# A change to a kernel

A Trainium2 kernel in Tile. Each change is traced through the code before it is run; then its result is given, and at the end why.

## The reference

~~~python
import jax, jax.numpy as jnp
from jax import lax
import numpy as np
D_MODEL = 2048
BATCH = 1
SEQ = 256
DEPTH = 1
CHUNK = 64
HEAD_DIM = 128
MIX_WIDTH = D_MODEL
N_HEADS_FOX = MIX_WIDTH // (2 * HEAD_DIM)
N_HEADS_SB = MIX_WIDTH // (2 * HEAD_DIM)
WIDTH_FOX = N_HEADS_FOX * HEAD_DIM
WIDTH_SB = N_HEADS_SB * HEAD_DIM
IN_COLS = 3 * WIDTH_FOX + N_HEADS_FOX + 3 * WIDTH_SB
D_FF = ((8 * D_MODEL // 3 + 255) // 256) * 256
CONV_WIDTH = 3
Q_BLOCK = 128
EPS = 1e-6
kernel_name = "fox_stickbreak_hybrid_convffn"
def rms_norm(x, g):
    x32 = x.astype(jnp.float32)
    y = x32 * lax.rsqrt(jnp.mean(x32 * x32, axis=-1, keepdims=True) + EPS)
    return (y * g.astype(jnp.float32)).astype(x.dtype)
def to_heads(t, n_heads):
    b, s, _ = t.shape
    return t.reshape(b, s, n_heads, HEAD_DIM).transpose(0, 2, 1, 3)
def from_heads(t):
    b, h, s, d = t.shape
    return t.transpose(0, 2, 1, 3).reshape(b, s, h * d)
def to_blocks(t):
    b, h, s = t.shape[:3]
    nb = s // Q_BLOCK
    t = t.reshape((b, h, nb, Q_BLOCK) + t.shape[3:])
    return jnp.moveaxis(t, 2, 0)
def from_blocks(t):
    nb, b, h, qb, d = t.shape
    return jnp.moveaxis(t, 0, 2).reshape(b, h, nb * qb, d)
def forgetting_attention(q, k, v, c):
    s_len = k.shape[2]
    scale = HEAD_DIM ** -0.5
    k_pos = jnp.arange(s_len)
    k32 = k.astype(jnp.float32)
    c32 = c.astype(jnp.float32)
    def block(args):
        qi, ci, bi = args
        logits = jnp.einsum('bhqd,bhkd->bhqk', qi.astype(jnp.float32), k32) * scale
        logits = logits + ci[..., None] - c32[:, :, None, :]
        q_pos = bi * Q_BLOCK + jnp.arange(Q_BLOCK)
        mask = k_pos[None, :] <= q_pos[:, None]
        logits = jnp.where(mask, logits, -jnp.inf)
        p = jax.nn.softmax(logits, axis=-1)
        return jnp.einsum('bhqk,bhkd->bhqd', p.astype(v.dtype), v)
    nb = s_len // Q_BLOCK
    out = lax.map(block, (to_blocks(q), to_blocks(c32), jnp.arange(nb)))
    return from_blocks(out)
def stick_breaking_attention(q, k, v):
    s_len = k.shape[2]
    scale = HEAD_DIM ** -0.5
    k_pos = jnp.arange(s_len)
    k32 = k.astype(jnp.float32)
    def block(args):
        qi, bi = args
        z = jnp.einsum('bhqd,bhkd->bhqk', qi.astype(jnp.float32), k32) * scale
        q_pos = bi * Q_BLOCK + jnp.arange(Q_BLOCK)
        mask = k_pos[None, :] < q_pos[:, None]
        log_beta = jax.nn.log_sigmoid(z)
        log_one_minus = jnp.where(mask, log_beta - z, 0.0)
        key_axis = log_one_minus.ndim - 1
        suffix = lax.cumsum(log_one_minus, axis=key_axis, reverse=True) - log_one_minus
        weights = jnp.where(mask, jnp.exp(log_beta + suffix), 0.0)
        return jnp.einsum('bhqk,bhkd->bhqd', weights.astype(v.dtype), v)
    nb = s_len // Q_BLOCK
    out = lax.map(block, (to_blocks(q), jnp.arange(nb)))
    return from_blocks(out)
def hybrid_mixer(h, w_in_l, b_forget_l, q_norm_l, k_norm_l, out_norm_fox_l, out_norm_sb_l, w_out_l):
    proj = h @ w_in_l
    splits = [WIDTH_FOX, 2 * WIDTH_FOX, 3 * WIDTH_FOX, 3 * WIDTH_FOX + N_HEADS_FOX,
              3 * WIDTH_FOX + N_HEADS_FOX + WIDTH_SB, 3 * WIDTH_FOX + N_HEADS_FOX + 2 * WIDTH_SB]
    qa, ka, va, fa, qb, kb, vb = jnp.split(proj, splits, axis=-1)
    qa = rms_norm(to_heads(qa, N_HEADS_FOX), q_norm_l)
    ka = rms_norm(to_heads(ka, N_HEADS_FOX), k_norm_l)
    log_f = jax.nn.log_sigmoid((fa + b_forget_l).astype(jnp.float32))
    c = jnp.cumsum(log_f, axis=1).transpose(0, 2, 1)
    out_a = forgetting_attention(qa, ka, to_heads(va, N_HEADS_FOX), c)
    out_b = stick_breaking_attention(to_heads(qb, N_HEADS_SB), to_heads(kb, N_HEADS_SB),
                                     to_heads(vb, N_HEADS_SB))
    merged = jnp.concatenate([rms_norm(from_heads(out_a), out_norm_fox_l),
                              rms_norm(from_heads(out_b), out_norm_sb_l)], axis=-1)
    return merged @ w_out_l
def conv_ffn(h, w_up_l, conv_w_l, conv_b_l, w_down_l):
    u = h @ w_up_l
    c = u.shape[-1]
    u = lax.conv_general_dilated(
        u, conv_w_l[:, None, :].astype(u.dtype), window_strides=(1,),
        padding=[(CONV_WIDTH - 1, 0)], dimension_numbers=('NWC', 'WIO', 'NWC'),
        feature_group_count=c) + conv_b_l
    gate, val = jnp.split(u, 2, axis=-1)
    return (jax.nn.silu(gate) * val) @ w_down_l
def setup_inputs(seed: int = 0) -> dict:
    key = jax.random.key(seed)
    ks = jax.random.split(key, 14)
    nrm = jax.random.normal
    f32 = jnp.float32
    return {
        "x": nrm(ks[0], (BATCH, SEQ, D_MODEL), f32),
        "attn_norm": 1.0 + 0.02 * nrm(ks[1], (DEPTH, D_MODEL), f32),
        "w_in": nrm(ks[2], (DEPTH, D_MODEL, IN_COLS), f32) * D_MODEL ** -0.5,
        "b_forget": 3.0 + 0.5 * nrm(ks[3], (DEPTH, N_HEADS_FOX), f32),
        "q_norm": 1.0 + 0.02 * nrm(ks[4], (DEPTH, HEAD_DIM), f32),
        "k_norm": 1.0 + 0.02 * nrm(ks[5], (DEPTH, HEAD_DIM), f32),
        "out_norm_fox": 1.0 + 0.02 * nrm(ks[6], (DEPTH, WIDTH_FOX), f32),
        "out_norm_sb": 1.0 + 0.02 * nrm(ks[7], (DEPTH, WIDTH_SB), f32),
        "w_out": nrm(ks[8], (DEPTH, MIX_WIDTH, D_MODEL), f32) * MIX_WIDTH ** -0.5,
        "ffn_norm": 1.0 + 0.02 * nrm(ks[9], (DEPTH, D_MODEL), f32),
        "w_up": nrm(ks[10], (DEPTH, D_MODEL, 2 * D_FF), f32) * D_MODEL ** -0.5,
        "conv_w": nrm(ks[11], (DEPTH, CONV_WIDTH, 2 * D_FF), f32) * CONV_WIDTH ** -0.5,
        "conv_b": 0.02 * nrm(ks[12], (DEPTH, 2 * D_FF), f32),
        "w_down": nrm(ks[13], (DEPTH, D_FF, D_MODEL), f32) * D_FF ** -0.5,
    }
def reference(x, attn_norm, w_in, b_forget, q_norm, k_norm, out_norm_fox, out_norm_sb,
              w_out, ffn_norm, w_up, conv_w, conv_b, w_down):
    for layer in range(DEPTH):
        h = rms_norm(x, attn_norm[layer])
        x = x + hybrid_mixer(h, w_in[layer], b_forget[layer], q_norm[layer], k_norm[layer],
                             out_norm_fox[layer], out_norm_sb[layer], w_out[layer])
        h = rms_norm(x, ffn_norm[layer])
        x = x + conv_ffn(h, w_up[layer], conv_w[layer], conv_b[layer], w_down[layer])
    return x
_drawn_inputs = setup_inputs
def setup_inputs(seed=0):
    import zlib
    import numpy as np
    out = dict(_drawn_inputs(seed))
    spreads = {}
    factors = {'q_norm': 6.291,
     'k_norm': 5.396,
     'out_norm_fox': 5.074,
     'out_norm_sb': 5.313,
     'ffn_norm': 4.844,
     'conv_b': 5.169}
    for name, (base, spread) in spreads.items():
        noise = np.random.default_rng([zlib.crc32(name.encode()), seed]).standard_normal(out[name].shape)
        drawn = base * np.exp(spread * noise) if base else spread * noise
        out[name] = __import__('jax').numpy.asarray(drawn.astype(out[name].dtype))
    for name, factor in factors.items():
        out[name] = (out[name] * factor).astype(out[name].dtype)
    return out
~~~

## The kernel

This version passes the check below. Parts that the changes do not touch are left out, as marked.

~~~python
from collections import deque
from contextlib import ExitStack, nullcontext
import concourse.bass as bass
import concourse.tile as tile
from concourse import mybir
from concourse._compat import with_exitstack
F32 = mybir.dt.float32
F32R = mybir.dt.float32r
AF = mybir.ActivationFunctionType
ALU = mybir.AluOpType
AX = mybir.AxisListType
P = 128
D = 2048
S = 256
NT = S // P
KT = D // P
HD = 128
NH = 8
WF = NH * HD
IN_COLS = 6 * WF + NH
DFF = 5632
NFT = DFF // P
EPS = 1e-6
BIG = -1.0e30
QSCALE = HD ** -0.5
C_ID, C_TRI, C_ONE = (P * i for i in range(3))
C_MF = 3 * P
C_MS, C_NTRI, C_NONE = (C_MF + P * i for i in range(1, 4))
C_COLS = C_MF + 4 * P
AHEAD = 200
WINDOW = 2
FFN_PARTS = [(max(f, 0), f + 8) for f in range(-4, NFT - 4, 8)]
# ... lines 33 to 52 left out
):
# ... lines 54 to 58 left out
    const = ctx.enter_context(tc.tile_pool(name="const", bufs=1))
    big = ctx.enter_context(tc.tile_pool(name="big", bufs=1))
    small = ctx.enter_context(tc.tile_pool(name="small", bufs=4))
    psa = ctx.enter_context(tc.tile_pool(name="psa", bufs=2, space=bass.MemoryType.PSUM))
    psb = ctx.enter_context(tc.tile_pool(name="psb", bufs=2, space=bass.MemoryType.PSUM))
    def f32(t):
        return t.bitcast(F32)
    NC2 = 2 * NFT
    cs = const.tile([P, C_MF], F32, name="cs")
    prow = const.tile([50, P], F32, name="prow")
    bf = const.tile([P, NH], F32, name="bf")
    x2 = big.tile([P, NT, D], F32, name="x2", tag="x2")
    xt = [x2[:, t, :] for t in range(NT)]
    xp = xf.rearrange("(t p) d -> p t d", p=P)
    def load_x(k, n):
        nc.sync.dma_start(x2[:, :, k * P : (k + n) * P], xp[:, :, k * P : (k + n) * P])
# ... lines 75 to 77 left out
    def load_parameters(masks):
        r0 = KT
        for src, n in (
            (ffn_norm, KT), (out_norm_fox, NH), (out_norm_sb, NH), (q_norm, 1), (k_norm, 1)
        ):
            nc.sync.dma_start(prow[r0 : r0 + n, :], src[0].rearrange("(n p) -> n p", p=P))
            r0 += n
        nc.sync.dma_start(cs[:, P:], cst[:, P:C_MF])
        nc.sync.dma_start(masks, cst[:, C_MF:])
        nc.sync.dma_start(bf, b_forget.to_broadcast([P, NH]))
    def rsqrt(out_, ss, scale, n):
        a = small.tile([P, n], F32, name="rs_a", tag=f"rs_a{n}")
        y = small.tile([P, n], F32, name="rs_y", tag=f"rs_y{n}")
        u = small.tile([P, n], F32, name="rs_u", tag=f"rs_u{n}")
        dve.tensor_scalar(a, ss, scale, EPS, op0=ALU.mult, op1=ALU.add)
        act.activation(y, a, AF.Ln)
        act.activation(y, y, AF.Exp, scale=-0.5)
        dve.tensor_tensor(u, a, y, op=ALU.mult)
        dve.tensor_tensor(u, u, y, op=ALU.mult)
        dve.tensor_scalar(u, u, -0.5, 1.5, op0=ALU.mult, op1=ALU.add)
        dve.tensor_tensor(out_, y, u, op=ALU.mult)
    pcol = const.tile([P, 50], F32, name="pcol")
    ga = const.tile([P, KT], F32, name="ga")
# ... lines 101 to 103 left out
    def columns(dst, rows, n):
        pp = psb.tile([P, 512], F32, name="pp", tag="t")
        nc.tensor.transpose(pp[:, :n], rows, ident[:n, :n])
        dve.tensor_copy(dst, pp[:, :n])
    hT = big.tile([P, KT, 2, S], F32R, name="hT")
    def transposed_split(k, g, n=2):
        ps = psb.tile([P, 2, S], F32, name="ps_x", tag="t")
# ... lines 111 to 124 left out
    def sums_of_squares(ss, c, tiles=range(NT)):
        for t in tiles:
            junk = late.tile([P, 512], F32, name="junk", tag="raw", bufs=4)
            act.activation(junk, xt[t][:, c * 512 : (c + 1) * 512], AF.Square, accum_out=ss[:, t, c : c + 1])
    def token_factors(ss, n, diagonal=True):
        rstd = const.tile([P, NT], F32, name=f"rstd{n}")
        ssum = small.tile([P, NT], F32, name="ssum", tag="ssum")
        dve.tensor_reduce(ssum, ss, axis=AX.X, op=ALU.add)
        rsqrt(rstd, ssum, 1.0 / D, NT)
        dg = []
        for t in range(NT if diagonal else 0):
            dg.append(small.tile([P, P], F32, name="dg", tag="dg", bufs=2))
            dve.tensor_scalar(dg[t], ident, rstd[:, t : t + 1], None, op0=ALU.mult)
        return rstd, dg
    def in_every_partition(dg, n, pool):
        R = pool.tile([P, S], F32, name=f"R{n}")
        pr = psb.tile([P, S], F32, name="pr", tag="t")
        for t in range(NT):
            nc.tensor.matmul(pr[:, t * P : (t + 1) * P], ones, dg[t], start=t == 0, stop=t == NT - 1)
        dve.tensor_copy(R, pr)
        return R
    waiting = deque()
    def step():
        for g in list(waiting)[:WINDOW]:
            if next(g, g) is g:
                waiting.remove(g)
    def finish():
        while waiting:
            step()
    def load(src):
        raw = wraw.tile([P, 2048], F32, name="w_raw", tag="w_raw")
        a, b = src.shape[1:]
        nc.sync.dma_start(raw[:, : a * b].rearrange("p (a b) -> p a b", a=a), src)
        return raw
    def split(raw, a, b):
        hi = whi.tile([P, 2048], F32R, name="w_hi", tag="w_hi")
        lo = wlo.tile([P, 2048], F32R, name="w_lo", tag="w_lo")
        n = a * b
        act.copy(hi[:, :n], raw[:, :n])
        dve.tensor_tensor(lo[:, :n], raw[:, :n], f32(hi[:, :n]), op=ALU.subtract)
        return (
            hi[:, :n].rearrange("p (a b) -> p a b", a=a),
            lo[:, :n].rearrange("p (a b) -> p a b", a=a),
        )
    def weights(src, a, b):
        with tc.high_priority(offset=AHEAD):
            return split(load(src), a, b)
    def rows_of(w, k0, n, c0, cols):
        return w[k0 * P : (k0 + n) * P, c0 : c0 + cols].rearrange("(k p) c -> p k c", p=P)
    def in_three(accs, parts, n, lhs, starts, stops, more=False):
        hi, lo = parts
        order = [(i, l, hi) for i in range(n) for l in range(2)] + [(i, 0, lo) for i in range(n)]
        for j, (i, l, r) in enumerate(order):
            for t, o in enumerate(accs):
                nc.tensor.matmul(
                    o, lhs(i, l, t), r[:, i, :], start=starts and j == 0,
                    stop=stops and j == 3 * n - 1, skip_group_check=more,
                )
    def of_half(h, part, t):
        return h[:, part, t * P : (t + 1) * P]
    def token_major(lhs, w, k0, nk, c0, cols):
        acc = psa.tile([P, NT, 512], F32, name="acc", tag="acc")
        for k in range(0, nk, 4):
            parts = weights(rows_of(w, k0 + k, 4, c0, cols), 4, cols)
            in_three(
                [acc[:, t, :cols] for t in range(NT)], parts, 4,
                lambda i, part, t: of_half(lhs(k + i), part, t), k == 0, k + 4 == nk,
            )
            step()
        return acc
    def from_features(acc, parts, kh, n=8):
# ... lines 196 to 211 left out
    def feature_major(w, c0, pool, tag):
        acc = pool.tile([P, 2, 512], F32, name="pu", tag=tag)
        for kh in range(2):
            from_features(acc, weights(rows_of(w, 8 * kh, 8, c0, 2 * P), 8, 2 * P), kh)
            step()
        return acc
    def summed(pool, acc, tag, **kw):
        t2 = pool.tile([P, 2, S], F32, name="t2", tag=tag, **kw)
        with tc.high_priority(offset=2 * AHEAD):
            act.copy(t2, acc[:, :, S:])
            dve.tensor_tensor(t2, acc[:, :, :S], t2, op=ALU.add)
        return t2
    with ExitStack() as actx:
        at = actx.enter_context(tc.tile_pool(name="at", bufs=1))
        pss = actx.enter_context(tc.tile_pool(name="pss", bufs=2, space=bass.MemoryType.PSUM))
        tmp = actx.enter_context(tc.tile_pool(name="tmp", bufs=2))
        wraw = actx.enter_context(tc.tile_pool(name="wraw", bufs=3))
        whi = actx.enter_context(tc.tile_pool(name="whi", bufs=2))
        wlo = actx.enter_context(tc.tile_pool(name="wlo", bufs=2))
        late = actx.enter_context(tc.tile_pool(name="late", bufs=1))
        def project(c0, cols):
            return token_major(lambda k: hT[:, k], wi, 0, KT, c0, cols)
        def scaled(dst, ps, t):
            act.activation(dst, ps, AF.Identity, scale=rstd1[:, t : t + 1])
        def to_heads(dst, rows, t, scale):
            ps = psb.tile([P, 4, P], F32, name="ps_h", tag="t")
            for h in range(4):
                nc.tensor.transpose(ps[:, h, :], rows[:, h * HD : (h + 1) * HD], ident)
            full, hi, lo = dst[t]
            for o in (full, hi):
                if o is not None:
                    act.activation(o, ps, AF.Identity, scale=scale)
            if lo is not None:
                dve.scalar_tensor_tensor(lo, ps, scale, f32(hi), op0=ALU.mult, op1=ALU.subtract)
        def fox_rows(acc, dst, g, steps=2):
            rows = []
            for t in range(NT):
                raw = late.tile([P, 512], F32, name="raw", tag="raw", bufs=4)
                scaled(raw, acc[:, t, :], t)
                rows.append(raw)
            for t in range(NT):
                raw = rows[t]
                r3 = raw.rearrange("p (h d) -> p h d", h=4)
                sq = late.tile([P, 512], F32, name="sq", tag="raw", bufs=4)
                dve.tensor_tensor(sq, raw, raw, op=ALU.mult)
                ss = small.tile([P, 4], F32, name="ss", tag="ss")
                dve.tensor_reduce(ss, sq.rearrange("p (h d) -> p h d", h=4), axis=AX.X, op=ALU.add)
                r = small.tile([P, 4], F32, name="r", tag="r")
                rsqrt(r, ss, 1.0 / HD, 4)
# ... lines 261 to 266 left out
        oT = [late.tile([P, 2, S], F32R, name=f"oT{h}") for h in range(NH)]
        vA_low = late.tile([P, WF], F32R, name="vA_low", tag="two_heads")
        done = []
        ssq = [late.tile([P, S], F32, name=f"ssq{i}") for i in range(2)]
        def attended(po, h, g, group):
            if len(done) == NH:
                two = late.tile([P, 2, 2, S], F32R, name="oT89", tag="two_heads")
                oT.extend([two[:, 0], two[:, 1]])
                oT.extend(late.tile([P, 2, S], F32R, name=f"oT{i}") for i in range(NH + 2, 2 * NH - 4))
# ... lines 276 to 280 left out
            dve.scalar_tensor_tensor(
                o[:, 1, :], po, g[:, h : h + 1], f32(o[:, 0, :]), op0=ALU.mult, op1=ALU.subtract
            )
            if h == 0:
                act.activation(ssq[group], po, AF.Square)
            else:
                sq = tmp.tile([P, S], F32, name="osq", tag="t1", bufs=3)
                act.activation(sq, po, AF.Square)
                dve.tensor_tensor(ssq[group], ssq[group], sq, op=ALU.add)
        zeros = at.tile([P, S], mybir.dt.bfloat16, name="zeros")
        dve.memset(zeros, 0.0)
# ... lines 292 to 296 left out
        idle = pss.tile([P, S], F32, name="idle", tag="s")
        def keep_busy(n):
            for _ in range(n):
                nc.tensor.matmul(idle, zeros[:, :P], zeros, start=True, stop=True)
        ss1 = const.tile([P, NT, 4], F32, name="ss1")
        def opening():
            acc = psa.tile([P, NT, 512], F32, name="acc", tag="acc")
            pairs = [[(0, 1), (1, 1)]] + [[(0, 2)]] * 7
            raws, parts = [], []
            def load_w(c, which=None, queue=nc.sync):
                if c == len(raws):
                    raw = wraw.tile([P, 2048], F32, name="w_raw", tag="w_raw")
                    raws.extend([raw[:, :1024], raw[:, 1024:]])
                for i, n in [(which, 1)] if which is not None else [(0, 2)]:
                    queue.dma_start(
                        raws[c][:, i * 512 : (i + n) * 512].rearrange("p (a b) -> p a b", a=n),
                        rows_of(wi, 2 * c + i, n, 0, 512),
                    )
            def split_w(c):
                hi = whi.tile([P, 2048], F32R, name="w_hi", tag="w_hi")
                lo = wlo.tile([P, 2048], F32R, name="w_lo", tag="w_lo")
                parts.append([t[:, :1024].rearrange("p (a b) -> p a b", a=2) for t in (hi, lo)])
                for i, n in pairs[c]:
                    cols = slice(i * 512, (i + n) * 512)
                    if c == i == 0:
                        dve.tensor_copy(hi[:, cols], raws[c][:, cols])
                        for k in range(2):
                            transposed_split(k, ga, 1)
                    else:
                        act.copy(hi[:, cols], raws[c][:, cols])
                    dve.tensor_tensor(
                        lo[:, cols], raws[c][:, cols], f32(hi[:, cols]), op=ALU.subtract
                    )
            def multiply(c, i, n, high):
                hi, lo = (p[:, i : i + n] for p in parts[c])
                order = [(j, l, hi) for j in range(n) for l in range(2)] if high else [(j, 0, lo) for j in range(n)]
                for m, (j, l, r) in enumerate(order):
                    for t in range(NT):
                        nc.tensor.matmul(
                            acc[:, t, :], of_half(hT[:, 2 * c + i + j], l, t), r[:, j, :],
                            start=high and c == i == m == 0, stop=not high and c == 7 and m == n - 1,
                        )
            load_x(0, 2)
# ... lines 340 to 357 left out
            def behind(c):
                transposed_split(2 * c + 2, ga)
                split_w(c + 1)
            multiply(0, 0, 1, True)
            multiply(0, 1, 1, True)
            behind(0)
            sums_of_squares(ss1, 0, [0])
            multiply(0, 0, 1, False)
            multiply(0, 1, 1, False)
            for c in range(1, 8):
                if c < 7:
                    behind(c)
                sums_of_squares(ss1, c // 2, [c % 2])
                if c == 2:
                    load_w(6)
                    load_w(7)
                multiply(c, 0, 2, True)
                multiply(c, 0, 2, False)
            return acc
        with tc.high_priority(offset=AHEAD), tc.manual_schedule(
# ... lines 378 to 380 left out
        masks = late.tile([P, 4 * P], F32, name="masks", tag="raw", bufs=4)
        load_parameters(masks)
        rstd1, _ = token_factors(ss1, 1, diagonal=False)
        columns(pcol, prow, 50)
        masksR = at.tile([P, 4 * P], F32R, name="masksR")
# ... lines 386 to 391 left out
        gq = const.tile([P, 1], F32, name="gq")
        dve.tensor_scalar(gq, g_q, QSCALE, None, op0=ALU.mult)
        low = big.tile([P, 2, 16 * P], F32R, name="low", tag="x2")
        scored = []
        def of_four(t):
            return t.rearrange("p (h s) -> p h s", h=4)
        def full_tile(name):
            return at.tile([P, 4, P], F32, name=name, tag="full", bufs=4)
        def high_tile(name):
            return at.tile([P, 4, S], F32R, name=name, tag="high", bufs=2)
        def fox_queries(half):
            hi, lo = (of_four(low[:, half, 4 * P * i : 4 * P * (i + 1)]) for i in range(2))
            return (full_tile(f"qA{half}"), None, None), (None, hi, lo)
        def fox_keys(half):
            hi, lo = high_tile(f"kA{half}"), of_four(low[:, half, 8 * P :])
            return (full_tile(f"kA{half}_0"), hi[:, :, :P], lo[:, :, :P]), (None, hi[:, :, P:], lo[:, :, P:]), (hi, lo)
        def of_parts(o, a, b, start, stop):
            for i, (j, k) in enumerate(((0, 0), (0, 1), (1, 0))):
                nc.tensor.matmul(o, a[j], b[k], start=start and i == 0, stop=stop and i == 2)
        qT0 = fox_queries(0)
        waiting.append(fox_rows(acc_q0, qT0, gq, 4))
        step()
        vA = (at.tile([P, WF], F32R, name="vA"), vA_low, at.tile([P, WF], F32, name="vA_t1"))
        def values(dst, acc):
            hi, lo, rest = dst
            scaled(hi, acc[:, 0, :], 0)
            scaled(rest, acc[:, 1, :], 1)
            dve.scalar_tensor_tensor(
                lo, acc[:, 0, :], rstd1[:, 0:1], f32(hi), op0=ALU.mult, op1=ALU.subtract
            )
        lf = at.tile([P, NT, NH], F32, name="lf")
        for j in range(3):
            acc = project(2 * WF + 344 * j, 344)
            n = 344 if j < 2 else 336
            for t in range(NT):
                if j == 2:
                    dve.scalar_tensor_tensor(
                        lf[:, t, :], acc[:, t, 336:344], rstd1[:, t : t + 1], bf,
                        op0=ALU.mult, op1=ALU.add,
                    )
            values([v[:, 344 * j : 344 * j + n] for v in vA], acc[:, :, :n])
        c_of = at.tile([P, NT, NH], F32, name="c_of")
        minus_c = [at.tile([P, 4, S], F32, name=f"minus_c{i}", tag=f"minus_c{i}") for i in range(2)]
        dram = actx.enter_context(tc.tile_pool(name="dram", bufs=1, space=bass.MemoryType.DRAM))
        c_rows = dram.tile([NH, S], F32, name="c_rows")
        def gates():
            la = tmp.tile([P, NT, NH], F32, name="la", tag="la")
            act.activation(la, lf, AF.Abs)
            act.activation(la, la, AF.Exp, scale=-1.0)
            act.activation(la, la, AF.Ln, bias=1.0)
            dve.scalar_tensor_tensor(lf, lf, 0.0, la, op0=ALU.min, op1=ALU.subtract)
            yield
            pc = psb.tile([P, NT, NH], F32, name="pc", tag="t")
            nc.tensor.matmul(pc[:, 0, :], tri, lf[:, 0, :], start=True, stop=False)
            nc.tensor.matmul(pc[:, 1, :], ones, lf[:, 0, :], start=False, stop=False)
            nc.tensor.matmul(pc[:, 1, :], tri, lf[:, 1, :], start=False, stop=True)
            dve.tensor_copy(c_of, pc)
            yield
            pr = psb.tile([P, S], F32, name="pcr", tag="t")
            for t in range(NT):
                nc.tensor.transpose(pr[:NH, t * P : (t + 1) * P], c_of[:, t, :], ident)
            mine = tmp.tile([P, S], F32, name="mine", tag="t1", bufs=3)
# ... lines 454 to 460 left out
        def weighted(v, hs, w):
            wp, w1 = w
            po = psb.tile([P, S], F32, name="ps_o", tag="t")
            for i, (j, k) in enumerate(((0, 0), (0, 1), (1, 0))):
                nc.tensor.matmul(po, v[j][:, hs], wp[:, k], start=i == 0, stop=False)
            nc.tensor.matmul(po[:, P:], v[2][:, hs], w1, start=False, stop=True)
            return po
        def weights_tiles(name):
            return (
                tmp.tile([P, 2, S], F32R, name=name, tag="pT"),
                tmp.tile([P, P], F32, name=f"{name}1", tag="pT1"),
            )
        def fox_head(h, qT, kT, first):
# ... lines 474 to 476 left out
            ps = pss.tile([P, 3, P], F32, name="ps_s", tag="s")
            s0, s1 = ps[:, 0, :], ps[:, 1:3, :].rearrange("p a b -> p (a b)")
            j = h % 4
            nc.tensor.matmul(s0, qT[0][0][:, j, :], kT[0][0][:, j, :], start=True, stop=False)
            of_parts(s1, [t[:, j, :] for t in qT[1][1:]], [t[:, j, :] for t in kT[2]], False, True)
            scored.append(h)
            pr = tmp.tile([P, 3, P], F32, name="pr", tag="pr")
            p0, p1 = pr[:, 0, :], pr[:, 1:3, :].rearrange("p a b -> p (a b)")
            for o, s, t in ((p0, s0, 0), (p1, s1, 1)):
                dve.scalar_tensor_tensor(
                    o, minus_c[h // 4][:, h % 4, : (t + 1) * P], c_of[:, t, h : h + 1], s, op0=ALU.add, op1=ALU.add
                )
            diagonal = pr[:, 0::2, :]
            dve.tensor_tensor(diagonal, diagonal, mask2, op=ALU.add)
            nm = small.tile([P, NT], F32, name="nm", tag="nm")
            dve.tensor_reduce(nm[:, 0:1], p0, axis=AX.X, op=ALU.max, negate=True)
            dve.tensor_reduce(nm[:, 1:2], p1, axis=AX.X, op=ALU.max, negate=True)
            l = small.tile([P, NT], F32, name="l", tag="l")
            act.activation(p0, p0, AF.Exp, bias=nm[:, 0:1], accum_out=l[:, 0:1])
            act.activation(p1, p1, AF.Exp, bias=nm[:, 1:2], accum_out=l[:, 1:2])
            rl = small.tile([P, NT], F32, name="rl", tag="rl")
            dve.reciprocal(rl, l)
            dve.tensor_scalar(p0, p0, rl[:, 0:1], None, op0=ALU.mult)
            dve.tensor_scalar(p1, p1, rl[:, 1:2], None, op0=ALU.mult)
            yield
            yield
            pt = pss.tile([P, 3, P], F32, name="ps_p", tag="s")
# ... lines 504 to 508 left out
            act.copy(pT1, pt[:, 2, :])
            dve.tensor_tensor(pT[:, 1], pt0, f32(pT[:, 0]), op=ALU.subtract)
            yield
            attended(weighted(vA, slice(h * HD, (h + 1) * HD), (pT, pT1)), h, g_fox, 0)
        for half in range(2):
            if half:
                qT = fox_queries(1)
                waiting.append(fox_rows(project(512, 512), qT, gq))
                step()
            else:
                qT = qT0
            kT = fox_keys(half)
# ... lines 521 to 526 left out
        R1 = at.tile([P, S], F32, name="R1")
        row1 = dram.tile([NT, P], F32, name="row1")
        for t in range(NT):
            nc.gpsimd.dma_start(row1[t : t + 1, :].rearrange("t p -> p t"), rstd1[:, t : t + 1])
        nc.gpsimd.dma_start(R1, row1.rearrange("t p -> (t p)").unsqueeze(0).to_broadcast([P, S]))
        def sb_heads(c0, scale, parts):
            heads = []
            for i in range(0, 4, 2):
                acc = feature_major(wi, c0 + i * P, psa, "acc")
                t2 = summed(tmp, acc, "t2", bufs=1)
                dve.scalar_tensor_tensor(
# ... lines 538 to 542 left out
                act.copy(full, t2[:, :, P:])
                dve.tensor_tensor(lo, some, f32(hi), op=ALU.subtract)
                heads.extend((full[:, j, :], hi[:, j, :], lo[:, j, :]) for j in range(2))
            return heads
        def last_rows(name, n):
            return [late.tile([P, 4 * P], F32R, name=name, tag="raw", bufs=4) for _ in range(n)]
        def sb_queries(half):
            places = []
            def parts(i):
                if not places:
                    assert scored[:4] == [0, 1, 2, 3]
                    lows = last_rows("q1_low", 2) if half else [low[:, 0, 4 * P * j : 4 * P * (j + 1)] for j in range(2)]
                    places.extend((full_tile(f"qB{half}_1"), high_tile(f"qB{half}"), lows))
                full, hi, lows = places
                return full[:, i : i + 2, :], hi[:, i : i + 2, :], lows[i // 2].rearrange("p (h s) -> p h s", h=2)
            return sb_heads(B0 + 512 * half, QSCALE, parts)
        def sb_keys(half):
            places = []
            def parts(i):
                if not places:
                    two = last_rows("k1_parts", 2) if half else [low[:, 0, 4 * P * j : 4 * P * (j + 1)] for j in (2, 3)]
                    places.extend((full_tile(f"kB{half}_1"), *(of_four(t) for t in two)))
                return tuple(o[:, i : i + 2, :] for o in places)
            return sb_heads(B0 + WF + 512 * half, 1.0, parts)
        def sb_head(h, qT, kT, v):
            (q1, *q), (k1, *k) = qT[h % 4], kT[h % 4]
            ps = pss.tile([P, 3, P], F32, name="ps_z", tag="s")
            z0, z1 = ps[:, 0:2, :].rearrange("p a b -> p (a b)"), ps[:, 2, :]
            zz = ps.rearrange("p a b -> p (a b)")
            mm = nc.tensor.matmul
            of_parts(z0, k, q, True, False)
            mm(z1, k1, q1, start=False, stop=True)
            scored.append(NH + h)
            e = tmp.tile([P, 3 * P], F32, name="e", tag="pr")
# ... lines 577 to 579 left out
            sp = tmp.tile([P, 3, P], F32, name="sp", tag="sp", bufs=1)
            diagonal = sp[:, 0::2, :]
            sp = sp.rearrange("p a b -> p (a b)")
            dve.scalar_tensor_tensor(sp, zz, 0.0, e, op0=ALU.max, op1=ALU.add)
            dve.tensor_tensor(diagonal, diagonal, limit2, op=ALU.min)
            sps = tmp.tile([P, 2, 3 * P], F32R, name="sps", tag="sps")
            act.copy(sps[:, 0, :], sp)
            dve.tensor_tensor(sps[:, 1, :], sp, f32(sps[:, 0, :]), op=ALU.subtract)
            yield
            for i in range(2):
                s = sps[:, i, :]
                mm(zz, ntri[:, :P], s, start=False, stop=False, skip_group_check=True)
                mm(ps[:, 1, :], ntri[:, P:], s[:, 2 * P :], start=False, stop=i == 1, skip_group_check=True)
            e = tmp.tile([P, 3, P], F32, name="e", tag="pr")
            act.activation(e, ps, AF.Exp)
# ... lines 595 to 598 left out
            dve.tensor_tensor(w1, e[:, 2, :], limit, op=ALU.min)
            dve.tensor_tensor(w[:, 1], e0, f32(w[:, 0]), op=ALU.subtract)
            yield
            attended(weighted(v, slice((h % 4) * HD, (h % 4 + 1) * HD), (w, w1)), h, g_sb, 1)
        for half in range(2):
# ... lines 604 to 607 left out
            v = [
                at.tile([P, 512], dt, name=f"{name}{half}", tag=tag, bufs=1)
# ... lines 610 to 614 left out
        ss2 = const.tile([P, NT, 4], F32, name="ss2")
        def next_rows(c):
            for k in range(4 * c, 4 * c + 4, 2):
                transposed_split(k, g_ffn)
            yield
        for group in range(2):
            rg = const.tile([P, NT], F32, name=f"rg{group}")
            if group == 1:
                finish()
            for c in range(4):
                acc = token_major(lambda k: oT[group * NH + k], wo, group * NH, NH, 512 * c, 512)
                if group == c == 0:
                    assert scored[: NH + 4] == list(range(NH + 4))
                    x2 = big.tile([P, NT, D], F32, name="x2", tag="x2")
# ... lines 629 to 631 left out
                if c == 0:
                    pg = psb.tile([P, NT], F32, name="pg", tag="t")
# ... lines 634 to 639 left out
                for t in range(NT):
                    xs = xt[t][:, c * 512 : (c + 1) * 512]
                    dve.scalar_tensor_tensor(
                        xs, acc[:, t, :], rg[:, t : t + 1], xs, op0=ALU.mult, op1=ALU.add
                    )
                if group == 1:
# ... lines 646 to 648 left out
    ccol = const.tile([P, 4, NC2], F32, name="ccol")
    wlo = ctx.enter_context(tc.tile_pool(name="wlo2", bufs=3))
    whi = ctx.enter_context(tc.tile_pool(name="whi2", bufs=3))
    wraw = ctx.enter_context(tc.tile_pool(name="wraw2", bufs=4))
    wsum = ctx.enter_context(tc.tile_pool(name="wsum", bufs=1))
    ff = ctx.enter_context(tc.tile_pool(name="ff", bufs=2))
    fu = ctx.enter_context(tc.tile_pool(name="fu", bufs=1))
    psf = ctx.enter_context(tc.tile_pool(name="psf", bufs=2, space=bass.MemoryType.PSUM))
    crow = ff.tile([NC2, 4, P], F32, name="crow", tag="val", bufs=1)
    nc.sync.dma_start(crow[:, :3, :], conv_w[0].rearrange("w (n p) -> n w p", p=P))
    nc.sync.dma_start(crow[:, 3, :], conv_b[0].rearrange("(n p) -> n p", p=P))
    up = [fu.tile([P, 2, 2 + S], F32, name=f"up{i}") for i in range(2)]
# ... lines 661 to 663 left out
    def parameters():
        pc = psb.tile([P, 4, NC2], F32, name="pcc", tag="t")
        for i in range(4):
            nc.tensor.transpose(pc[:, i, :], crow[:, i, :], ident[:NC2, :NC2])
        dve.tensor_copy(ccol, pc)
    steps = []
    def new_step(load, sums, prepare, matmuls, follow=None):
        steps.append((load, sums, prepare, matmuls, follow))
    class Part:
        def __init__(self, f_lo, f_hi):
            self.f_lo, self.f_hi = f_lo, f_hi
            self.pairs, self.gates, self.sums = [], [], []
    def convolved(ps, f0, tag, bufs):
        u = up[f0 // 2 % 2 ^ (f0 >= NFT)]
        yield
        t2 = ff.tile([P, 2, S], F32, name="t2", tag="t2")
        act.copy(t2, ps[:, :, S:])
        dve.tensor_tensor(t2, ps[:, :, :S], t2, op=ALU.add)
        R = tokens[0].unsqueeze(1).to_broadcast([P, 2, S])
        dve.tensor_tensor(u[:, :, 2:], t2, R, op=ALU.mult)
        yield
        yield
        a = ff.tile([P, 2, S], F32, name=tag, tag=tag, bufs=bufs)
        taps = [ff.tile([P, 2, S], F32, name="tap", tag="t2") for _ in range(2)]
# ... lines 688 to 700 left out
        for tap in taps:
            dve.tensor_tensor(a, a, tap, op=ALU.add)
        return a
    def gate_follows(part, ps, f0):
        a = yield from convolved(ps, f0, "gate", 4)
        yield
        act.activation(a, a, AF.Silu)
        part.gates.append(a)
    T5, S2, S4, T7 = (0, 1), (1, 1), (1, 0), (0, 0)
    def val_follows(part, ps, f0):
        a = yield from convolved(ps, NFT + f0, "val", 1)
        gate = part.gates[(f0 - part.f_lo) // 2]
        dve.tensor_tensor(gate, gate, a, op=ALU.mult)
        yield
        g2 = ff.tile([P, 2, 2, S], F32R, name="g2", tag="g2", bufs=7)
        act.copy(g2[:, 0], gate)
        yield
        dve.tensor_tensor(g2[:, 1], gate, f32(g2[:, 0]), op=ALU.subtract)
        part.pairs.append(g2)
        if part.f_hi == NFT:
            return
        half = (part.f_hi - part.f_lo) // 4
        n = len(part.pairs) - 1 - half
        if n >= 0:
            g1, g2 = part.gates[n], part.gates[n + half]
            a11, a21 = g1[:, :, :P], g1[:, :, P:]
            a12, a22 = g2[:, :, :P], g2[:, :, P:]
            dve.tensor_tensor(a11, a11, a21, op=ALU.subtract)
            dve.tensor_tensor(a21, a21, a22, op=ALU.subtract)
            dve.scalar_tensor_tensor(a22, a11, -1.0, a22, op0=ALU.mult, op1=ALU.subtract)
            dve.tensor_tensor(a12, a12, a22, op=ALU.add)
        if n == half - 1:
            both = [(part.gates[n], part.gates[n + half]) for n in range(half)]
            yield
            for gs in both:
                s = ff.tile([P, 2, 2, 2, S], F32R, name="s", tag="s")
                for i, g in enumerate(gs):
                    act.copy(s[:, 0, i], g)
                part.sums.append(s)
            yield
            for s, gs in zip(part.sums, both):
                for i, g in enumerate(gs):
                    dve.tensor_tensor(s[:, 1, i], g, f32(s[:, 0, i]), op=ALU.subtract)
    def up_pieces(part, f0, follows):
        c0 = f0 * P + (DFF if follows is val_follows else 0)
        cell = []
        def piece(kh):
            mem = {}
            def loads():
                mem["raw"] = load(rows_of(wu, 8 * kh, 8, c0, 2 * P))
            def prepare():
                mem["parts"] = split(mem["raw"], 8, 2 * P)
            def matmuls():
                if kh == 0:
                    cell.append(psa.tile([P, 2, 512], F32, name="pu", tag="acc"))
                from_features(cell[0], mem["parts"], kh, 8 if c0 else 4)
            new_step(loads, None, prepare, matmuls, (lambda: follows(part, cell[0], f0)) if kh else None)
        piece(0)
        yield
        piece(1)
        yield
    def added(c, ps, t, op=ALU.add, final=False, n=512):
        xs = xt[t][:, c : c + n]
        dve.tensor_tensor(xs, xs, ps, op=op)
        if final:
            nc.sync.dma_start(of[t * P : (t + 1) * P, c : c + n], xs)
        yield
    def down_in_seven(part, c0):
        nk = (part.f_hi - part.f_lo) // 2
        w11, w12, w21, w22 = (
            rows_of(wd, part.f_lo + nk * h, nk, c0 + i * 512, 512) for h in range(2) for i in range(2)
        )
        mem = {}
        def of_pairs(h, t):
            return lambda i, p, _: part.pairs[(nk * h + i) // 2][:, p, i % 2, t * P : (t + 1) * P]
        def of_sums(q):
            n, t = q
            return lambda i, p, _: part.sums[i // 2][:, p, n, i % 2, t * P : (t + 1) * P]
        def plus(into, src):
            nc.gpsimd.dma_start(
                mem[into][:, : nk * 512].rearrange("p (a b) -> p a b", a=nk), src, accum_op=ALU.add
            )
        def product(bank, new, lhs, weights, to, op=ALU.add, load_=None, sums=None, then=None):
            t, h = to
            def loads():
                for name, src in load_ or ():
                    mem[name] = load(src)
            def prepare():
                mem["parts", bank, to] = split(mem[weights], nk, 512)
                if then:
                    then()
            def matmuls():
                if new:
                    pool, tag = (psf, "a") if bank == "bank_a" else (psb, "t")
                    mem[bank] = pool.tile([P, 512], F32, name=bank, tag=tag)
                in_three([mem[bank]], mem["parts", bank, to], nk, lhs(), new, True, more=not new)
            new_step(
                loads, sums, prepare, matmuls,
                lambda: added(c0 + 512 * h, mem[bank], t, op),
            )
        def sum_of(a, b, into, then=None):
            def sums():
                if into not in mem:
                    mem[into] = wsum.tile([P, 2048], F32, name="w_sum", tag="w_sum")
                w, x, y = (mem[m][:, : nk * 512] for m in (into, a, b))
                dve.tensor_tensor(w, x, y, op=ALU.add)
                if then:
                    then()
            return sums
        product("bank_a", True, lambda: of_pairs(0, 0), "11", (0, 0), load_=[("11", w11)])
        yield
        product("bank_c", True, lambda: of_pairs(1, 0), "21", (0, 0), load_=[("21", w21)])
        yield
        product("bank_b", True, lambda: of_sums(T5), "w", (1, 1), load_=[("12", w12)], sums=sum_of("11", "12", "w", lambda: plus("12", w22)))
        yield
        product("bank_a", False, lambda: of_sums(S2), "w", (0, 1), ALU.subtract, [("22", w22)], sum_of("w", "22", "w"), lambda: plus("w", w21))
        yield
        product("bank_a", False, lambda: of_sums(T7), "12", (1, 1), ALU.subtract)
        yield
        product("bank_b", False, lambda: of_sums(S4), "22", (0, 1))
        yield
        product("bank_a", False, lambda: of_pairs(1, 1), "w", (1, 0))
        yield
    def down_plain(part, c):
        n = (part.f_hi - part.f_lo) // 4
        ends = c == D - 512
        sizes = [(0, 0, 512), (1, 0, 256), (1, 256, 256)] if ends else [(t, 0, 512) for t in range(NT)]
        cells = []
        def piece(kh):
            mem = {}
            def loads():
                mem["raw"] = load(rows_of(wd, part.f_lo + 4 * kh, 4, c, 512))
            def prepare():
                mem["parts"] = split(mem["raw"], 4, 512)
            def product(some):
                hi, lo = mem["parts"]
                order = [(i, l, hi) for i in range(4) for l in range(2)] + [(i, 0, lo) for i in range(4)]
                for j, (i, l, r) in enumerate(order):
                    g = part.pairs[2 * kh + i // 2][:, :, i % 2]
                    for (t, c0, cols), o in some:
                        nc.tensor.matmul(
                            o, of_half(g, l, t), r[:, i, c0 : c0 + cols],
                            start=kh == 0 and j == 0, stop=kh == n - 1 and j == 11,
                        )
            def matmuls():
                if kh == 0 and ends:
                    for i, (_, _, cols) in enumerate(sizes):
                        pool, tag = (psf, "a") if i < 2 else (psb, "t")
                        cells.append(pool.tile([P, 512], F32, name="bank_a", tag=tag)[:, :cols])
                elif kh == 0:
                    acc = psa.tile([P, NT, 512], F32, name="acc", tag="acc")
                    cells.extend(acc[:, t, :] for t in range(NT))
                both = list(zip(sizes, cells))
                for some in [[b] for b in both] if ends and kh == n - 1 else [both]:
                    product(some)
            def follow():
                for (t, c0, cols), o in zip(sizes, cells):
                    yield from added(c + c0, o, t, final=True, n=cols)
            new_step(loads, None, prepare, matmuls, follow if kh == n - 1 else None)
        for kh in range(n):
            piece(kh)
            yield
    last = None
    for f_lo, f_hi in FFN_PARTS:
        part = Part(f_lo, f_hi)
        pieces = [
            p for f in range(f_lo, f_hi, 2) for follows in (gate_follows, val_follows)
            for p in [up_pieces(part, f, follows)] * 2
        ]
        behind = deque(g for c in (0, 1024) for g in [down_in_seven(last, c)] * 7 if last)
        for i, piece in enumerate(pieces):
            next(piece)
            if i >= 16 - 14 and behind:
                next(behind.popleft())
        last = part
    for c in (0, 1024):
        halves = [down_plain(last, c + i * 512) for i in range(2)]
        for g in halves + halves:
            next(g)
    ctx.enter_context(
        tc.manual_schedule(
            engines={mybir.EngineType.PE, mybir.EngineType.DVE, mybir.EngineType.Activation, mybir.EngineType.SP}
        )
    )
    LOAD, SUM, SPLIT = 6, 4, 2
    following = []
    def follow():
        following[:] = [g for g in following if next(g, g) is not g]
    for n in range(-LOAD, len(steps) + 8):
        def at(ahead, what):
            if 0 <= n + ahead < len(steps) and steps[n + ahead][what]:
                return steps[n + ahead][what]()
        with tc.high_priority(offset=2 * AHEAD) if n < 0 else nullcontext():
            at(LOAD, 0)
            follow()
# ... lines 896 to 908 left out
def _constants():
    import numpy as np
    c = np.zeros((P, C_COLS), np.float32)
    i, j = np.arange(P)[:, None], np.arange(P)[None, :]
    c[:, C_ID : C_ID + P] = i == j
    c[:, C_TRI : C_TRI + P] = i <= j
    c[:, C_ONE : C_ONE + P] = 1.0
    c[:, C_NTRI : C_NTRI + P] = np.where(i >= j, -1.0, 0.0)
    c[:, C_NONE : C_NONE + P] = -1.0
    c[:, C_MF : C_MF + P] = np.where(j > i, BIG, 0.0)
    c[:, C_MS : C_MS + P] = np.where(i >= j, 0.0, -BIG)
    return c
_INS = [
# ... lines 922 to 924 left out
_OUTS = [((1, S, D), "float32")]
def kernel(**inputs):
# ... lines 927 to 930 left out
    from concourse.bass_utils import run_bass_kernel_spmd as _run
    nc = _bacc.Bacc("TRN2", target_bir_lowering=False, num_devices=1)
    given = {name: _np.ascontiguousarray(inputs[name]) for name in _INS}
    given["cst"] = _constants()
    arrays, args = {}, []
    for name, a in given.items():
        arrays[f"in_{name}_dram"] = a
        args.append(nc.dram_tensor(f"in_{name}_dram", a.shape, _mybir.dt.from_np(a.dtype), kind="ExternalInput").ap())
    for i, (shape, dtype) in enumerate(_OUTS):
        dt = _mybir.dt.from_np(_np.dtype(dtype))
        args.append(nc.dram_tensor(f"out_{i}_dram", shape, dt, kind="ExternalOutput").ap())
# ... lines 942 to 947 left out
~~~

## The check

Each version is built for the chip and then run in the instruction-level simulator with its race detector on. The run must end, and the outputs must be finite and agree with the reference within bounds. A version can fail by a data race, a semaphore race, a deadlock, NaN or inf, wrong values, a read of memory that it has not written, or a refusal by the build. The simulator fills memory that was never written with NaN and refuses most reads of bytes that still belong to an earlier tile. Tile gives a tile its slot at its first write; tiles of one tag take their slots in the order in which the code first writes them, while other ready work may be reordered; a deadlock over slots is found when the kernel is built.

## Change 1, to the kernel above

~~~diff
--- before.py
+++ after.py
@@ -717,8 +717,6 @@
         yield
         dve.tensor_tensor(g2[:, 1], gate, f32(g2[:, 0]), op=ALU.subtract)
         part.pairs.append(g2)
-        if part.f_hi == NFT:
-            return
         half = (part.f_hi - part.f_lo) // 4
         n = len(part.pairs) - 1 - half
         if n >= 0:
@@ -765,7 +763,7 @@
         if final:
             nc.sync.dma_start(of[t * P : (t + 1) * P, c : c + n], xs)
         yield
-    def down_in_seven(part, c0):
+    def down_in_seven(part, c0, final=False):
         nk = (part.f_hi - part.f_lo) // 2
         w11, w12, w21, w22 = (
             rows_of(wd, part.f_lo + nk * h, nk, c0 + i * 512, 512) for h in range(2) for i in range(2)
@@ -780,7 +778,7 @@
             nc.gpsimd.dma_start(
                 mem[into][:, : nk * 512].rearrange("p (a b) -> p a b", a=nk), src, accum_op=ALU.add
             )
-        def product(bank, new, lhs, weights, to, op=ALU.add, load_=None, sums=None, then=None):
+        def product(bank, new, lhs, weights, to, op=ALU.add, load_=None, sums=None, then=None, ends=False):
             t, h = to
             def loads():
                 for name, src in load_ or ():
@@ -796,7 +794,7 @@
                 in_three([mem[bank]], mem["parts", bank, to], nk, lhs(), new, True, more=not new)
             new_step(
                 loads, sums, prepare, matmuls,
-                lambda: added(c0 + 512 * h, mem[bank], t, op),
+                lambda: added(c0 + 512 * h, mem[bank], t, op, final and ends),
             )
         def sum_of(a, b, into, then=None):
             def sums():
@@ -809,17 +807,17 @@
             return sums
         product("bank_a", True, lambda: of_pairs(0, 0), "11", (0, 0), load_=[("11", w11)])
         yield
-        product("bank_c", True, lambda: of_pairs(1, 0), "21", (0, 0), load_=[("21", w21)])
+        product("bank_c", True, lambda: of_pairs(1, 0), "21", (0, 0), load_=[("21", w21)], ends=True)
         yield
         product("bank_b", True, lambda: of_sums(T5), "w", (1, 1), load_=[("12", w12)], sums=sum_of("11", "12", "w", lambda: plus("12", w22)))
         yield
         product("bank_a", False, lambda: of_sums(S2), "w", (0, 1), ALU.subtract, [("22", w22)], sum_of("w", "22", "w"), lambda: plus("w", w21))
         yield
-        product("bank_a", False, lambda: of_sums(T7), "12", (1, 1), ALU.subtract)
-        yield
-        product("bank_b", False, lambda: of_sums(S4), "22", (0, 1))
-        yield
-        product("bank_a", False, lambda: of_pairs(1, 1), "w", (1, 0))
+        product("bank_a", False, lambda: of_sums(T7), "12", (1, 1), ALU.subtract, ends=True)
+        yield
+        product("bank_b", False, lambda: of_sums(S4), "22", (0, 1), ends=True)
+        yield
+        product("bank_a", False, lambda: of_pairs(1, 1), "w", (1, 0), ends=True)
         yield
     def down_plain(part, c):
         n = (part.f_hi - part.f_lo) // 4
@@ -845,7 +843,7 @@
             def matmuls():
                 if kh == 0 and ends:
                     for i, (_, _, cols) in enumerate(sizes):
-                        pool, tag = (psf, "a") if i < 2 else (psb, "t")
+                        pool, tag = ((psa, "acc"), (psf, "a"), (psb, "t"))[i]
                         cells.append(pool.tile([P, 512], F32, name="bank_a", tag=tag)[:, :cols])
                 elif kh == 0:
                     acc = psa.tile([P, NT, 512], F32, name="acc", tag="acc")
@@ -873,10 +871,10 @@
             if i >= 16 - 14 and behind:
                 next(behind.popleft())
         last = part
-    for c in (0, 1024):
-        halves = [down_plain(last, c + i * 512) for i in range(2)]
-        for g in halves + halves:
-            next(g)
+    seven = down_in_seven(last, 0, final=True)
+    halves = [down_plain(last, 1024 + i * 512) for i in range(2)]
+    for g in "0ss01sssss1":
+        next(seven if g == "s" else halves[int(g)])
     ctx.enter_context(
         tc.manual_schedule(
             engines={mybir.EngineType.PE, mybir.EngineType.DVE, mybir.EngineType.Activation, mybir.EngineType.SP}
~~~

### Trace

1. The hunks, in order.
 - `val_follows`: the early return for `f_hi == NFT` goes, so the last part also rewrites its four `gate` tiles and writes two `s` tiles (tag `s`).
 - `down_in_seven(part, c0, final=False)`: a new flag.
 - `product(..., ends=False)`: a new flag.
 - `added(..., final and ends)`: a store to `of` on the SP queue from `xt`.
 - Products 2, 5, 6, 7 get `ends=True`.
 - `down_plain`: with `ends`, the three cells come from `psa`/`acc`, `psf`/`a`, `psb`/`t`.
 - Tail: columns 0 to 1023 go through `seven`, 1024 to 2047 through two `down_plain`, in the order `"0ss01sssss1"`.

2. Shapes. `FFN_PARTS` is (0,4), (4,12), (12,20), (20,28), (28,36), (36,44). The last has `half` = 2, `nk` = 4, four pairs. At the fourth pair n = 4-1-2 = 1 = `half - 1`, so both `s` tiles are built. `down_plain` has n = 2 pieces; the string holds seven `s`, two `0`, two `1`. Every generator is advanced exactly as often as it yields work.

3. Is a quadrant stored before its last add? Targets (t,h): products 1 and 2 add to (0,0); 3 and 5 to (1,1); 4 and 6 to (0,1); 7 alone to (1,0). The `ends` flags sit on 2, 5, 6, 7, the last of each. Columns 1024 upward are stored by `follow` with `final=True`. All of the output is covered once.

4. Step numbers. Let N be the step of the last up piece. In `behind`, 14 items go after pieces 2 to 15, so N+1 is the old part's last product. Then N+2 is A0 (`halves[0]`), N+3 s1, N+4 s2, N+5 A1, N+6 B0, N+7 s3, N+8 s4, N+9 s5, N+10 s6, N+11 s7, N+12 B1.

5. Do pairs and sums exist when read? The passing tail read `part.pairs[3]` at N+4 (second piece of its first half); s2 reads it also at N+4. After `part.pairs.append(g2)` come two more yields before the low halves of `s` are written. With at least the one printed `follow()` per trip, both are done by N+6, and s3 reads `part.sums` at N+7. The old `s` tiles are last read by the old sixth product at N-1. Closed. `pairs` hold copies taken before the gates are rewritten in place, so `of_pairs` still sees the plain values.

6. PSUM. The pools hold `psa` 2 x 2 banks, `psb` 2 and `psf` 2: eight banks. B's cells at N+6 take one slot of each pool. `psb` then sees bank_c (N+4, evacuated by its follow), B's third cell (N+6 to N+12) and bank_b (N+7 to N+10): two at a time once bank_c is evacuated, which precedes N+7. `psf` holds bank_a from N+3 to N+11 and B's second cell. A [P,512] tile under `acc` fits the larger slot. No cycle.

7. Raw weight slots, `wraw2`, 4. Loads occur at step-6, splits at step-2, sums at step-4 (`LOAD, SUM, SPLIT = 6, 4, 2`). Loads: A0 N-4, "11" N-3, "21" N-2, A1 N-1, B0 N, "12" N+1, "22" N+2, B1 N+6. Could "12" wait for "11", whose last reader is the sum that needs "12"? At N+1 the slots hold "11" (last read N+3), "21" (N+2), A1 (N+3), B0 (N+4). The split of "21" at N+2 frees one, before the sum at N+3. "22" then takes the slot of "11" or A1, both done in N+3, and its sum is at N+4. B1 finds B0 freed. Slots come from a free pool, so no fixed rotation ties "12" to "11". No deadlock appears.

8. `w_sum` has one buffer, and `mem["w"]` is a single tile updated in place. Does each product split the value meant for it? The writers and readers:
 - s3 sum: `sum_of("11", "12", "w", ...)`, w = B11+B12.
 - s3 split: `split(mem[weights], nk, 512)` with weights "w".
 - s4 sum: `sum_of("w", "22", "w")`, w = B11+B12+B22.
 - s4 split, then `plus("w", w21)`; s7 split.

 In the passing order an up piece lies between products: s3 at M+4, s4 at M+6. The s3 split comes in trip M+2 and the s4 sum also in trip M+2. The order inside that trip is left out, but the two coincide at the boundary.

 In the new tail s3 is N+7 and s4 is N+8, adjacent. The s4 sum runs in trip N+8-4 = N+4. The s3 split runs in trip N+7-2 = N+5. So whatever the order inside a trip, the sum for s4 overwrites w one trip before s3 splits it.

9. Does s3 really need w without B22? The gates after rewriting give T5 = A21-A22, S2 = A21-A11-A22, S4 = A12+A21-A11-A22, T7 = A11-A21. Quadrant (0,1) = T5·W3 + S4·B22 - A11·B11 - S2·W4 must equal A11·B12 + A12·B22. The A11 terms give W4 = B11+B12+B22; the A21 terms give W3 = W4 - B22 = B11+B12. So the two weights must differ, and the old spacing supplied that. Now W3 = B11+B12+B22.

10. Effect. bank_b gains (A21-A22)·B22. It is added to (1,1) by product 3 and, since product 6 accumulates in the same bank, to (0,1). The excess is the size of a whole block product over the last eight feature blocks, far from rounding. The data is finite.

11. Could it instead show as a race or unwritten read? Both sum and split act on `mem["w"]`; Tile orders them by their program order, sum first. w was fully written in trip N+3. The accesses are ordered, only in the wrong sequence.

12. The other shared tile: "12" is summed at N+3, gains `w22` by `plus`, and is split for s5 at N+7. "22" is summed at N+4 and split for s6 at N+8. `plus("w", w21)` follows the s4 split at N+6 and precedes the s7 split at N+9. These hold.

13. Weighing: build, slots, PSUM and lifetimes close. The early in-place update of `w` is certain on every schedule, as program order fixes it. The only reservation is that the loop's SUM and SPLIT calls lie in left-out lines, though their offsets are printed. The forecast is a completed run with finite but wrong columns 0 to 1023, chiefly in (0,1) and (1,1).

Verdict before the run: it gives wrong values (chance of passing: 5 in 100).

### Result

The version gave wrong values.

~~~text
output 0 (1, 256, 2048): relative error 1.988e-01 (under 2e-2 is asked for); farthest at (0, 214, 636): -31.440208435058594 for -1.0410938262939453
~~~

## Trying a fix

Steps 8 to 10 found it: relative error 1.988e-01, farthest at (0, 214, 636), is in the second token tile and second 512 columns, target (1,1), where product 3 lands. The repair must put a step between products 3 and 4.

~~~diff
--- before.py
+++ after.py
@@ -874,5 +874,5 @@
     seven = down_in_seven(last, 0, final=True)
     halves = [down_plain(last, 1024 + i * 512) for i in range(2)]
-    for g in "0ss01sssss1":
+    for g in "0ss01s1ssss":
         next(seven if g == "s" else halves[int(g)])
     ctx.enter_context(
~~~

Product 3 stays at N+7 and product 4 moves to N+9, the distance that passed, so the split and the next sum again meet in trip N+5. B1 loads at N+2 and "22" at N+3, and slots free by N+3. B's cells live shorter. Products 4 and 5 remain adjacent on bank_a: safe if the left-out matmul call comes after the printed `follow()`, which is likely. No second fault is apparent. Chance of passing: 88 in 100.

The patched version passed the check.

The pass confirms `"0ss01s1ssss"` as a cure, with all seven products kept; the patched version was not run on a chip. "The repair must put a step between" is too strong: a second tile for the fourth sum would also keep the third's value. The matmul order was a guess at left-out lines. What goes is the split last `down_plain` piece as final step; product 7 now ends the tail.

## Why change 1 failed

The rule comes from the code: program order fixes which value of a tile updated in place a split reads, and Tile keeps that order whether or not it is the one the arithmetic needs. Before the change, an up piece between products put the third's split and the fourth's sum in one trip. The order inside it is left out; the passes indicate split first. A chip would compute the same wrong numbers (not run).

The trace in hindsight. The forecast was right, by the real cause; steps 8 and 9 decided it. Step 13 is too wide: "finite but wrong columns 0 to 1023". By the code (0,0) takes products 1 and 2 and (1,0) takes product 7, none of which uses `bank_b`, the only bank that the wrong split entered, so only columns 512 to 1023 are wrong. Step 10's "over the last eight feature blocks" is loose: A21 and A22 together draw on all eight, but (A21-A22)·B22 sums over `nk` = 4 block products. Steps 8 and 13 left the order inside a trip open, which the failing case does not need; the pass of the patched version, where both calls fall in trip N+5, indicates split before sum. The finite result settles the build, slot and lifetime doubts of steps 5 to 7.

To carry over. When steps of a software pipeline are reordered and a tile is updated in place at one lead and read at a shorter lead, recount the trips of each update and read: adjacent steps here let the next update overtake the read, though every access is ordered.
